# A change to a kernel

A Trainium2 kernel in Tile. Each change is traced through the code before it is run; then its result is given, and at the end why.

## The inputs

From the reference program:

~~~python
D_MODEL = 1024
BATCH = 1
SEQ = 512
DEPTH = 2
D_FF = 2816
N_HEADS = 16
N_KV_GROUPS = 2
HEADS_PER_GROUP = N_HEADS // N_KV_GROUPS
HEAD_DIM = 64
CMP_LEN = 32
CMP_STRIDE = 16
CMP_HIDDEN = 256
SEL_LEN = 64
N_SELECT = 16
WINDOW = 512
Q_BLOCK = 128
POOL_WINDOWS = (2, 4, 8, 16)
POOL_GROUP_DIM = 128
POOL_WIDTH = len(POOL_WINDOWS) * POOL_GROUP_DIM
N_BRANCHES = 2
Q_WIDTH = N_HEADS * HEAD_DIM
KV_WIDTH = N_KV_GROUPS * HEAD_DIM
N_NSA_GATES = 3 * N_HEADS
IN_SPLITS = (Q_WIDTH, KV_WIDTH, KV_WIDTH, KV_WIDTH, KV_WIDTH, KV_WIDTH, KV_WIDTH,
             N_NSA_GATES, POOL_WIDTH, N_BRANCHES * D_MODEL)
IN_WIDTH = sum(IN_SPLITS)
RMS_EPS = 1e-6
ALIBI_MAX_BIAS = 8.0
kernel_name = "hybrid_pool_nsa_macaron_gated"
_drawn_inputs = setup_inputs
def setup_inputs(seed: int = 0) -> dict:
    key = jax.random.key(seed)
    ks = jax.random.split(key, 24)
    def dense(k, shape, fan_in):
        return jax.random.normal(k, shape, jnp.float32) * (fan_in ** -0.5)
    def gain(k, shape):
        return 1.0 + 0.01 * jax.random.normal(k, shape, jnp.float32)
    L = DEPTH
    return {
        "x": jax.random.normal(ks[0], (BATCH, SEQ, D_MODEL), jnp.float32),
        "ffn1_norm": gain(ks[1], (L, D_MODEL)),
        "ffn1_w_gate": dense(ks[2], (L, D_MODEL, D_FF), D_MODEL),
        "ffn1_w_up": dense(ks[3], (L, D_MODEL, D_FF), D_MODEL),
        "ffn1_w_down": dense(ks[4], (L, D_FF, D_MODEL), D_FF),
        "mix_norm": gain(ks[5], (L, D_MODEL)),
        "w_in": dense(ks[6], (L, D_MODEL, IN_WIDTH), D_MODEL),
        "cmp_pos": 0.1 * jax.random.normal(ks[7], (L, CMP_LEN, HEAD_DIM), jnp.float32),
        "cmp_k_w1": dense(ks[8], (L, CMP_LEN * HEAD_DIM, CMP_HIDDEN), CMP_LEN * HEAD_DIM),
        "cmp_k_w2": dense(ks[9], (L, CMP_HIDDEN, HEAD_DIM), CMP_HIDDEN),
        "cmp_v_w1": dense(ks[10], (L, CMP_LEN * HEAD_DIM, CMP_HIDDEN), CMP_LEN * HEAD_DIM),
        "cmp_v_w2": dense(ks[11], (L, CMP_HIDDEN, HEAD_DIM), CMP_HIDDEN),
        "pool_w": dense(ks[12], (L, len(POOL_WINDOWS), POOL_GROUP_DIM, POOL_GROUP_DIM), POOL_GROUP_DIM),
        "pool_scale": 1.0 + 0.1 * jax.random.normal(ks[13], (L, POOL_WIDTH), jnp.float32),
        "w_branch_pool": dense(ks[14], (L, POOL_WIDTH, D_MODEL), POOL_WIDTH),
        "w_branch_nsa": dense(ks[15], (L, Q_WIDTH, D_MODEL), Q_WIDTH),
        "w_out": dense(ks[16], (L, D_MODEL, D_MODEL), D_MODEL),
        "ffn2_norm": gain(ks[17], (L, D_MODEL)),
        "ffn2_w_gate": dense(ks[18], (L, D_MODEL, D_FF), D_MODEL),
        "ffn2_w_up": dense(ks[19], (L, D_MODEL, D_FF), D_MODEL),
        "ffn2_w_down": dense(ks[20], (L, D_FF, D_MODEL), D_FF),
        "final_norm": gain(ks[21], (D_MODEL,)),
    }
def setup_inputs(seed=0):
    import zlib
    import numpy as np
    out = dict(_drawn_inputs(seed))
    spreads = {}
    factors = {'ffn1_norm': 8.0,
     'mix_norm': 7.584,
     'cmp_pos': 2.876,
     'ffn2_norm': 8.0,
     'final_norm': 5.479}
    for name, (base, spread) in spreads.items():
        noise = np.random.default_rng([zlib.crc32(name.encode()), seed]).standard_normal(out[name].shape)
        drawn = base * np.exp(spread * noise) if base else spread * noise
        out[name] = __import__('jax').numpy.asarray(drawn.astype(out[name].dtype))
    for name, factor in factors.items():
        out[name] = (out[name] * factor).astype(out[name].dtype)
    return out
~~~

## The kernel

This version passes the check below.

~~~python
from contextlib import ExitStack
import numpy as np
import concourse.bacc as _bacc
import concourse.bass as bass
import concourse.tile as tile
from concourse import mybir
from concourse.bass_utils import run_bass_kernel_spmd
from concourse.masks import make_identity
F32 = mybir.dt.float32
F32R = mybir.dt.float32r
AF = mybir.ActivationFunctionType
ALU = mybir.AluOpType
AX = mybir.AxisListType
P = 128
T = 512
TB = T // P
D = 1024
ND = D // P
DEPTH = 2
NFF = 2816 // P
H = 16
G = 2
DH = 64
NCMP = 31
EPS = 1e-6
MASKED = 1e30
OFF_KC, OFF_KS, OFF_KW, OFF_GATE = 1024, 1280, 1536, 1792
OFF_POOL, OFF_GP, OFF_GA = 1840, 2352, 3376
SLOPES = [float(np.float32(2.0 ** (-(h + 1) / 2))) for h in range(H)]
BANKS = {"mm": 2, "sc": 2, "pt": 3, "pv": 1}
FF_CHUNKS = ((0, 8), (8, 8), (16, 6))
ROWS = {"ffn1_norm": 0, "mix_norm": 16, "ffn2_norm": 32, "final_norm": 48,
        "pool_scale": 56, "cmp_pos": 64}
N_ROWS = 96
def f32(ap):
    return ap.bitcast(F32)
def bc(ap, axis, n):
    return ap.unsqueeze(axis).broadcast_to(
        list(ap.shape[:axis]) + [n] + list(ap.shape[axis:])
    )
class Trunk:
    def __init__(self, ctx, tc, io):
        self.tc, self.nc, self.io = tc, tc.nc, io
        self.dx = {}
        self.sb = ctx.enter_context(tc.tile_pool(name="sb", bufs=1))
        self.ps = ctx.enter_context(
            tc.tile_pool(name="ps", bufs=2, space=bass.MemoryType.PSUM)
        )
        self.dr = ctx.enter_context(
            tc.tile_pool(name="dr", bufs=1, space=bass.MemoryType.DRAM)
        )
    def unit(self, tag, bufs, dt=F32, name=None, shape=(P, T)):
        return self.sb.tile(list(shape), dt, tag=tag, bufs=bufs, name=name or tag)
    def whole(self, shape, name, bufs=1):
        n = int(np.prod(shape[1:]))
        t = self.unit(name, bufs, F32, name, (P, -(-n // 64) * 64))[:, :n]
        return t if len(shape) == 2 else t.rearrange("p (a b) -> p a b", a=shape[1])
    def s(self, name="s"):
        return self.unit("s", 5, F32, name)
    def pr(self, name="pr"):
        return self.unit("pr", 5, F32R, name)
    def big(self, dt, name):
        return self.unit("A", 3, dt, name, (P, 8, T))
    def sm(self, w, name="sm"):
        return self.unit("sm", 12, F32, name, (P, w))
    def bank(self, tag):
        return self.ps.tile([P, T], F32, tag=tag, bufs=BANKS[tag], name="ps_" + tag)
    def load(self, src, kt, cols):
        raw = self.unit("wr", 3, F32, "wr", (P, 2048))
        v = raw[:, : kt * cols].rearrange("p (k c) -> p k c", k=kt)
        self.nc.sync.dma_start(v, src.rearrange("(k p) c -> p k c", p=P))
        return v
    def wsplit(self, v):
        a, b = v.shape[1], v.shape[2]
        out = []
        for nm in ("wh", "wl"):
            t = self.unit("w", 6, F32R, nm, (P, 1024))
            out.append(t[:, : a * b].rearrange("p (a b) -> p a b", a=a))
        hi, lo = out
        self.split(hi, lo, v)
        return hi, lo
    def split(self, hi, lo, src):
        self.nc.scalar.activation(hi, src, AF.Copy)
        self.nc.vector.tensor_sub(lo, src, f32(hi))
    def mm3(self, out, terms, first=True, last=True):
        n = len(terms)
        for i, (lh, ll, rh, rl) in enumerate(terms):
            self.nc.tensor.matmul(out, lh, rh, start=first and i == 0, stop=False)
            self.nc.tensor.matmul(out, lh, rl, start=False, stop=False)
            self.nc.tensor.matmul(out, ll, rh, start=False,
                                  stop=last and i == n - 1)
    def proj(self, tag, w, act):
        out = self.bank(tag)
        hi, lo = w
        self.mm3(
            out,
            [(hi[:, k], lo[:, k], act[k][0], act[k][1]) for k in range(hi.shape[1])],
        )
        return out
    def constants(self):
        nc, io = self.nc, self.io
        const = self.whole
        self.ident = const((P, P), "ident")
        make_identity(nc, self.ident)
        self.ones = const((P, P), "ones")
        nc.vector.memset(self.ones, 1.0)
        small = const((P, 64), "small")
        self.mhalf, self.qcol, self.block = (small[:, a:b] for a, b in ((0, 4), (4, 12), (12, 14)))
        nc.vector.memset(self.mhalf, -0.5)
        self.cols = const((P, N_ROWS), "cols")
    def load_columns(self, names):
        nc, io = self.nc, self.io
        rows = self.s("rows")[:, :P]
        r0 = min(ROWS[nm] for nm in names)
        n = 0
        for nm in names:
            src = io[nm]
            if nm == "cmp_pos":
                src = src.rearrange("l (a b) c -> (l a) (b c)", b=2)
            elif nm == "final_norm":
                src = src.rearrange("(k c) -> k c", c=P)
            else:
                src = src.rearrange("l (k c) -> (l k) c", c=P)
            r = ROWS[nm] - r0
            n = max(n, r + src.shape[0])
            nc.scalar.dma_start(rows[r : r + src.shape[0]], src)
        pt = self.bank("pv")
        nc.tensor.transpose(pt[:, :n], rows[:n], self.ident[:n, :n])
        nc.vector.tensor_copy(self.cols[:, r0 : r0 + n], pt[:, :n])
    def constants2(self):
        nc = self.nc
        const = self.whole
        self.dist = const((P, T), "dist")
        nc.gpsimd.iota(self.dist, pattern=[[-1, T]], base=384, channel_multiplier=1,
                       allow_small_or_imprecise_dtypes=True)
        nc.gpsimd.affine_select(out=self.dist, in_=self.dist, pattern=[[-1, T]],
                                compare_op=ALU.is_ge, fill=MASKED, base=384,
                                channel_multiplier=1)
        self.distc = const((P, T), "distc")
        for j in range(4):
            sl = self.distc[32 * j : 32 * j + 32]
            nc.gpsimd.iota(sl, pattern=[[1, T]], base=-31, channel_multiplier=-16,
                           allow_small_or_imprecise_dtypes=True)
            nc.gpsimd.affine_select(out=sl, in_=sl, pattern=[[1, T]],
                                    compare_op=ALU.is_ge, fill=MASKED, base=-31,
                                    channel_multiplier=-16)
        for h in range(H):
            e = h % 2
            nc.gpsimd.memset(self.qcol[e * DH : e * DH + DH, h // 2 : h // 2 + 1],
                             -(DH ** -0.5) / SLOPES[h])
        nc.gpsimd.memset(self.block, 0.0)
        for j in range(4):
            nc.gpsimd.memset(self.block[32 * j : 32 * j + 32, j % 2 : j % 2 + 1], 1.0)
        self.ramp = const((P, 4, 16), "ramp")
        for g in range(4):
            for t in range(2 << g):
                nc.gpsimd.memset(self.ramp[:, g, t : t + 1],
                                 float(np.float32((2 << g) / (t + 1))))
    def gain(self, x, col):
        g = self.cols[:, col : col + 1]
        hi = self.unit("xg", 16, F32R, "xh")
        lo = self.unit("xg", 16, F32R, "xl")
        self.gained = (
            self.nc.scalar.activation(hi, x, AF.Copy, scale=g),
            self.nc.vector.scalar_tensor_tensor(lo, x, g, f32(hi), ALU.mult, ALU.subtract),
        )
        return hi, lo
    def norm_piece(self, d, x, row, split=True):
        nc = self.nc
        if d == 0:
            self.xnext = []
        if split:
            self.xnext.append(self.gain(x, row + d))
        if d == 0:
            self.acc = self.s("acc")
            nc.scalar.activation(self.acc, x, AF.Square)
        else:
            sq = self.s("sq")
            nc.scalar.activation(sq, x, AF.Square)
            nc.vector.tensor_add(self.acc, self.acc, sq)
        if d == ND - 1:
            self.xg, self.inv = self.xnext, None
    def stats(self):
        nc = self.nc
        st = self.bank("pv")
        for tb in range(TB):
            nc.tensor.matmul(st[:, 2 * tb : 2 * tb + 2], self.acc[:, tb * P : tb * P + P],
                             self.ones[:, :2], start=True, stop=True)
        self.inv_rms(st[:, : 2 * TB : 2])
        R = self.inv_rms_rows() if self.xg else None
        self.inv = (self.inv[0], R)
    @property
    def R(self):
        if self.inv is None:
            self.stats()
        return self.inv[1]
    @property
    def rcol(self):
        if self.inv is None:
            self.stats()
        return self.inv[0]
    def inv_rms(self, sums):
        v = self.sm(TB, "v")
        self.nc.vector.tensor_scalar(v, sums, 1.0 / D, EPS, ALU.mult, ALU.add)
        rcol = self.whole((P, TB), "rcol", 2)
        self.nc.gpsimd.tensor_tensor(rcol, v, self.mhalf, op=ALU.pow)
        self.inv = (rcol, None)
    def inv_rms_rows(self):
        nc = self.nc
        dg = self.s("dg").rearrange("p (b c) -> p b c", b=TB)
        nc.vector.tensor_mul(dg, bc(self.ident, 1, TB), bc(self.rcol, 2, P))
        rp = self.bank("pv")
        nc.tensor.matmul(rp, self.ones, dg.rearrange("p b c -> p (b c)"), start=True, stop=True)
        R = self.unit("R", 1, F32, "R")
        nc.vector.tensor_copy(R, rp)
        return R
    def run_steps(self, steps, nxt=0):
        fetches = [i for i, (f, _) in enumerate(steps) if f]
        for i, (_, run) in enumerate(steps):
            while nxt < len(fetches) and (nxt == 0 or fetches[nxt - 1] <= i):
                steps[fetches[nxt]][0]()
                nxt += 1
            run()
    def units(self, src, n, kt, cols, cut, use, rows=False, pre=None):
        steps = []
        per = (kt if rows else cols) // cut
        for b in range(n):
            box = {}
            for u in range(per):
                def fetch(b=b, u=u, box=box):
                    if u == 0:
                        box["raw"] = self.load(src(b), kt, cols)
                    raw, sl = box["raw"], slice(u * cut, u * cut + cut)
                    box[u] = self.wsplit(raw[:, sl] if rows else raw[:, :, sl])
                    if pre:
                        pre(b * per + u)
                def run(b=b, u=u, box=box):
                    use(b * per + u, box.pop(u))
                steps.append((fetch, run))
        return steps
    def ffn(self, wg, wu, wd, on_x):
        nc = self.nc
        steps = []
        for ci, (f0, nf) in enumerate(FF_CHUNKS):
            last = ci == len(FF_CHUNKS) - 1
            st = {"act": []}
            def cols(w, f0=f0):
                return lambda b: w[:, f0 * P + b * 256 : f0 * P + b * 256 + 256]
            def gate(i, w, st=st):
                g = self.proj("sc", w, self.xg)
                z = st[i] = self.s("z")
                nc.vector.tensor_mul(z, g, self.R)
                nc.scalar.activation(z, z, AF.Silu)
            def up(i, w, st=st):
                up = self.proj("pt", w, self.xg)
                if i % 4 == 0:
                    st["t"] = self.big(F32R, "act")
                z, u = st.pop(i), self.s("u")
                nc.vector.tensor_mul(u, up, self.R)
                nc.vector.tensor_mul(u, u, z)
                hi, lo = st["t"][:, i % 4], st["t"][:, 4 + i % 4]
                self.split(hi, lo, u)
                st["act"].append((hi, lo))
            def down(d, w, st=st, last=last):
                o = self.proj("mm", w, st["act"])
                x = self.x[d]
                nc.vector.scalar_tensor_tensor(x, o, 0.5, x, ALU.mult, ALU.add)
                if last:
                    on_x(d, x)
            g = self.units(cols(wg), nf // 2, 8, 256, P, gate)
            u = self.units(cols(wu), nf // 2, 8, 256, P, up)
            for i in range(0, nf, 2):
                steps += g[i : i + 2] + u[i : i + 2]
            steps += self.units(
                lambda b, f0=f0, nf=nf: wd[f0 * P : (f0 + nf) * P, b * 256 : b * 256 + 256],
                4, nf, 256, P, down)
        return steps
    def key_cmp_in(self, j, w):
        p = self.proj("mm", w, self.xg)
        xt = self.unit("pc", 2, F32, "Xc").rearrange("p (g t) -> p g t", g=G)
        for g in range(G):
            for par in range(2):
                rows = slice(g * DH, g * DH + DH)
                self.nc.vector.tensor_mul(xt[par * DH : par * DH + DH, g],
                                          p[rows, par::2], self.R[rows, par::2])
        self.Xc[j] = xt
    def keys(self, br, w):
        nc = self.nc
        p = self.proj("mm", w, self.xg)
        kk = self.s("kk")
        nc.vector.tensor_mul(kk, p, self.R)
        for g in range(G):
            same = slice(g * DH, g * DH + DH)
            other = slice(DH - g * DH, 2 * DH - g * DH)
            src, hi, lo = kk[same], self.KH[g], self.KL[g]
            nc.scalar.activation(hi[same, br], src, AF.Copy)
            nc.vector.tensor_sub(lo[same, br], src, f32(hi[same, br]))
            nc.scalar.activation(hi[other, br], src, AF.Copy)
            nc.vector.tensor_sub(lo[other, br], src, f32(hi[same, br]))
    def values(self, tb):
        nc = self.nc
        p = self.bank("mm")
        blk = slice(tb * P, tb * P + P)
        self.mm3(p[:, :304], [(xh[:, blk], xl[:, blk], self.wvh[:, k, :304],
                               self.wvl[:, k, :304]) for k, (xh, xl) in enumerate(self.xg)])
        pv = p[:, :256].rearrange("p (a c) -> p a c", a=4)
        r = self.rcol[:, tb : tb + 1]
        nc.scalar.activation(self.V[:, tb, :, 0], pv, AF.Copy, scale=r)
        nc.vector.scalar_tensor_tensor(self.V[:, tb, :, 1], pv, r,
                                       f32(self.V[:, tb, :, 0]), ALU.mult, ALU.subtract)
        nc.scalar.activation(self.gates[:, tb], p[:, 256:304], AF.Sigmoid, scale=r)
    def key_value_steps(self, l):
        nc = self.nc
        w_in = self.io["w_in"][l]
        self.Xc = [None, None]
        box = {}
        def fetch_kv(br):
            off = (OFF_KS, OFF_KW)[br]
            if br == 0:
                self.wvh, self.wvl = self.big(F32R, "wvh"), self.big(F32R, "wvl")
            raw = self.load(w_in[:, off : off + 256], 8, 256)
            box[br] = self.wsplit(raw[:, :, :P])
            c = slice(br * P, br * P + P)
            self.split(self.wvh[:, :, c], self.wvl[:, :, c], raw[:, :, P:])
            if br == 1:
                gr = self.s("gr")[:, : 8 * 48].rearrange("p (k c) -> p k c", k=8)
                nc.sync.dma_start(
                    gr, w_in[:, OFF_GATE : OFF_GATE + 48].rearrange("(k p) c -> p k c", p=P))
                self.split(self.wvh[:, :, 256:304], self.wvl[:, :, 256:304], gr)
        def run_kv(br):
            if br == 0:
                self.KH = [self.unit("K", 4, F32R, "KH", (P, 2, T)) for _ in range(G)]
                self.KL = [self.unit("K", 4, F32R, "KL", (P, 2, T)) for _ in range(G)]
            self.keys(br, box.pop(br))
        def run_v(tb):
            if tb == 0:
                self.V = self.unit("V", 1, F32R, "V", (P, TB, 4, 2, DH))
                self.gates = self.unit("gates", 1, F32, "gates", (P, TB, 48))
            self.values(tb)
        steps = self.units(lambda b: w_in[:, OFF_KC : OFF_KC + 256], 1, 8, 256, P, self.key_cmp_in)
        steps += [(lambda br=br: fetch_kv(br), lambda br=br: run_kv(br)) for br in range(2)]
        steps += [(None, lambda tb=tb: run_v(tb)) for tb in range(TB)]
        return steps
    def compress_steps(self, l, which):
        nc, io = self.nc, self.io
        w1 = io[("cmp_k_w1", "cmp_v_w1")[which]][l]
        w2 = io[("cmp_k_w2", "cmp_v_w2")[which]][l]
        pos = self.cols[:, ROWS["cmp_pos"] + 16 * l : ROWS["cmp_pos"] + 16 * l + 16]
        st = {}
        def blocks(i):
            X = self.Xc[which]
            bl = self.s("bl")[:, :256].rearrange("p (k m) -> p k m", k=4)
            nc.vector.memset(bl[:, :, 62:], 0.0)
            b4 = bl[:, :, :62].rearrange("p k (g n) -> p k g n", g=G)
            for g in range(G):
                src = bass.AP(tensor=X.tensor, offset=X[:, g, 4 * i : 4 * i + 1].offset,
                              ap=[list(X.ap[0]), [1, 4], [8, NCMP]])
                nc.vector.tensor_add(b4[:, :, g], src, bc(pos[:, 4 * i : 4 * i + 4], 2, NCMP))
            hl = self.pr("blk").rearrange("p (k r m) -> p k r m", k=4, r=2)
            self.split(hl[:, :, 0], hl[:, :, 1], bl)
            st[i] = hl.rearrange("p k r m -> p k (r m)")
        def use(i, w):
            if i == 0:
                st["hid"] = self.bank("sc")
            bl = st.pop(i)
            for k in range(4):
                for part in range(2):
                    nc.tensor.matmul(st["hid"][:, :256], bl[:, k], w[part][:, k],
                                     start=i + k + part == 0, stop=i == 3 and k == 3 and part == 1)
        steps = self.units(lambda b: w1[b * 1024 : b * 1024 + 1024], 2, 8, 256, 4, use, rows=True,
                           pre=blocks)
        steps.append((None, lambda: self.compress_out(w2, st["hid"], which)))
        return steps
    def compress_out(self, w2, hid, which):
        nc = self.nc
        hs = self.s("hs")[:62, :256]
        nc.scalar.activation(hs, hid[64:126, :256], AF.Copy)
        nc.vector.tensor_add(hs, hid[:62, :256], hs)
        nc.scalar.activation(hs, hs, AF.Gelu_apprx_tanh)
        tp = self.bank("pt")
        for c in range(2):
            nc.tensor.transpose(tp[:, c * 62 : c * 62 + 62], hs[:, c * P : c * P + P],
                                self.ident[:62, :62])
        w2r = self.s("w2r")[:, :128].rearrange("p (c d) -> p c d", c=2)
        nc.sync.dma_start(w2r, w2.rearrange("(c p) d -> p c d", p=P))
        w2h, w2l = self.pr("w2h"), self.pr("w2l")
        if which == 0:
            hh, hl = self.pr("hh")[:, :124], self.pr("hl")[:, :124]
            self.split(hh, hl, tp[:, :124])
            w2h, w2l = (w[:, :256].rearrange("p (c r d) -> p c r d", c=2, r=2)
                        for w in (w2h, w2l))
            self.split(w2h, w2l, bc(w2r, 2, 2))
            kp = self.bank("pv")
            self.mm3(kp[:, :62], [
                (w2h[:, c].rearrange("p r d -> p (r d)"), w2l[:, c].rearrange("p r d -> p (r d)"),
                 hh[:, c * 62 : c * 62 + 62], hl[:, c * 62 : c * 62 + 62]) for c in range(2)])
            self.Kc = []
            for g in range(G):
                kc = self.unit("Kc", 2, F32R, "Kc", (P, 2, 224))
                nc.gpsimd.memset(f32(kc), 0.0)
                self.split(kc[:, 0, 96:127], kc[:, 1, 96:127], kp[:, g * NCMP : g * NCMP + NCMP])
                self.Kc.append(kc)
            return
        hh, hl = (self.pr(n).rearrange("p (a j n) -> p a j n", a=4, j=4) for n in ("hh", "hl"))
        nc.gpsimd.memset(f32(hh), 0.0)
        nc.gpsimd.memset(f32(hl), 0.0)
        src = bc(tp[:, :124].rearrange("p (a n) -> p a n", a=4), 2, 4)
        for a in range(4):
            self.split(hh[:, a, :, :NCMP], hl[:, a, :, :NCMP], src[:, a])
        w2h, w2l = (w[:, :128].rearrange("p (c d) -> p c d", c=2) for w in (w2h, w2l))
        self.split(w2h, w2l, w2r)
        self.Vc = []
        for g in range(G):
            vp = self.bank("pv")
            self.mm3(vp[:, :DH], [
                (hh[:, 2 * c + g].rearrange("p j n -> p (j n)"),
                 hl[:, 2 * c + g].rearrange("p j n -> p (j n)"), w2h[:, c], w2l[:, c])
                for c in range(2)])
            vm = self.s("vm")[:, :128].rearrange("p (j d) -> p j d", j=2)
            nc.vector.tensor_mul(vm, bc(vp[:, :DH], 1, 2), bc(self.block, 2, DH))
            vc = self.unit("Vc", 2, F32R, "Vc", (P, 2, 2, DH))
            self.split(vc[:, :, 0], vc[:, :, 1], vm)
            self.Vc.append(vc)
    def pool_weights(self, l):
        nc = self.nc
        pw = self.s("pw").rearrange("p (g c) -> p g c", g=4)
        nc.sync.dma_start(pw, self.io["pool_w"][l].rearrange("g c d -> c g d"))
        self.pwh, self.pwl = (self.wvh[:, i : i + 4, 384:] for i in (0, 4))
        self.split(self.pwh, self.pwl, pw)
        self.mixed = self.big(F32R, "mixed")
    def pool_unit(self, l, g, w):
        nc = self.nc
        if g == 0:
            self.pool_weights(l)
        p = self.proj("mm", w, self.xg)
        u = self.s("u")
        nc.vector.tensor_mul(u, p, self.R)
        a = u
        for st in range(g + 1):
            sh = 1 << st
            b = self.s("win")
            nc.vector.tensor_copy(b[:, :sh], a[:, :sh])
            nc.vector.tensor_add(b[:, sh:], a[:, sh:], a[:, : T - sh])
            a = b
        n = 2 << g
        nc.vector.tensor_mul(a[:, :n], a[:, :n], self.ramp[:, g, :n])
        nc.vector.scalar_tensor_tensor(a, a, 1.0 / n, u, ALU.mult, ALU.subtract)
        dh, dl = self.pr("dh"), self.pr("dl")
        self.split(dh, dl, a)
        self.delta[g] = (dh, dl)
    def pool_mix(self, l, g):
        nc = self.nc
        dh, dl = self.delta.pop(g)
        p = self.bank("mm")
        self.mm3(p, [(self.pwh[:, g], self.pwl[:, g], dh, dl)])
        sc = self.cols[:, ROWS["pool_scale"] + 4 * l + g : ROWS["pool_scale"] + 4 * l + g + 1]
        hi, lo = self.mixed[:, g], self.mixed[:, 4 + g]
        nc.scalar.activation(hi, p, AF.Copy, scale=sc)
        nc.vector.scalar_tensor_tensor(lo, p, sc, f32(hi), ALU.mult, ALU.subtract)
    def query_unit(self, m, w):
        nc = self.nc
        p = self.proj("mm", w, self.xg)
        qn = self.s("qn")
        nc.vector.scalar_tensor_tensor(qn, p, self.qcol[:, m : m + 1], self.R, ALU.mult, ALU.mult)
        for e in range(2):
            q = self.unit("x", 8, F32R, "q")
            me, other = slice(e * DH, e * DH + DH), slice(DH - e * DH, 2 * DH - e * DH)
            nc.scalar.activation(q[me], qn[me], AF.Copy)
            nc.vector.tensor_sub(q[other], qn[me], f32(q[me]))
            self.qs[2 * m + e] = q
    def cmp_probs(self, qd):
        nc = self.nc
        kc = self.Kc[qd // 2]
        sp = self.bank("sc")
        for j in range(4):
            for part in range(2):
                nc.tensor.matmul(sp, kc[:, part, 96 - 32 * j : 224 - 32 * j], self.qs[4 * qd + j],
                                 start=j + part == 0, stop=j == 3 and part == 1)
        st = self.s("st")
        nc.vector.tensor_add(st, sp, self.distc)
        tp = self.bank("pt")
        for qb in range(TB):
            nc.tensor.transpose(tp[:, qb * P : qb * P + P], st[:, qb * P : qb * P + P], self.ident)
        t3 = tp.rearrange("p (a n) -> p a n", n=32)
        m = self.sm(16, "mc")
        nc.vector.tensor_reduce(m, t3, axis=AX.X, op=ALU.min)
        nc.vector.tensor_scalar(m, m, 1e20, None, ALU.min)
        e = self.s("ec")
        e3 = e.rearrange("p (a n) -> p a n", n=32)
        nc.vector.tensor_sub(e3, t3, bc(m, 2, 32))
        for j in range(4):
            ej = e3[:, j::4]
            nc.scalar.activation(ej, ej, AF.Exp, scale=-SLOPES[4 * qd + j])
        c = self.sm(16, "cc")
        nc.vector.tensor_reduce(c, e3, axis=AX.X, op=ALU.add)
        nc.vector.tensor_scalar(c, c, 1e-30, None, ALU.max)
        nc.vector.reciprocal(c, c)
        c3 = c.rearrange("p (b j) -> p b j", j=4)
        nc.vector.tensor_mul(c3, c3, self.gates[:, :, 12 * qd : 12 * qd + 12 : 3])
        nc.gpsimd.tensor_mul(e3, e3, bc(c, 2, 32))
        tp = self.bank("pt")
        for qb in range(TB):
            nc.tensor.transpose(tp[:, qb * P : qb * P + P], e[:, qb * P : qb * P + P], self.ident)
        self.pc[qd] = []
        for e in range(2):
            pc = self.unit("pc", 2, F32R, "pc")
            me, other = slice(e * DH, e * DH + DH), slice(DH - e * DH, 2 * DH - e * DH)
            nc.scalar.activation(pc[me], tp[me], AF.Copy)
            nc.vector.tensor_sub(pc[other], tp[me], f32(pc[me]))
            self.pc[qd].append(pc)
    def head_probs(self, h):
        nc = self.nc
        g, q = h // 8, self.qs.pop(h)
        m, c = self.sm(8, "m"), self.sm(8, "c")
        probs = self.probs[h] = {}
        def slot():
            i = self.tpos % 16
            self.tpos += 1
            return self.tbuf[i // 8][:, i % 8]
        def softmax_num(t, sp, i, nk):
            nc.vector.tensor_tensor_reduce(t, sp, self.dist[:, T - nk :], SLOPES[h], 3e38,
                                           ALU.add, ALU.min, m[:, i : i + 1])
            nc.scalar.activation(t, t, AF.Exp, scale=-1.0, bias=m[:, i : i + 1],
                                 accum_out=c[:, i : i + 1])
        for qb in range(TB):
            nk = P * (qb + 1)
            qq = q[:, qb * P : qb * P + P]
            if qb < 2:
                sp = self.bank("sc")[:, : 2 * nk]
                for i, K in enumerate((self.KH[g], self.KL[g])):
                    nc.tensor.matmul(sp, qq, K[:, :, :nk], start=i == 0, stop=i == 1)
                t2 = slot()[:, : 2 * nk].rearrange("p (r k) -> p r k", r=2)
                s2 = sp.rearrange("p (r k) -> p r k", r=2)
                for br in range(2):
                    softmax_num(t2[:, br], s2[:, br], 2 * qb + br, nk)
                    probs[qb, br] = t2[:, br]
            else:
                for br in range(2):
                    sp = self.bank("sc")[:, :nk]
                    for i, K in enumerate((self.KH[g], self.KL[g])):
                        nc.tensor.matmul(sp, qq, K[:, br, :nk], start=i == 0, stop=i == 1)
                    t = slot()[:, :nk]
                    softmax_num(t, sp, 2 * qb + br, nk)
                    probs[qb, br] = t
            ci = c[:, 2 * qb : 2 * qb + 2]
            nc.vector.reciprocal(ci, ci)
            nc.vector.tensor_mul(ci, ci, self.gates[:, qb, 3 * h + 1 : 3 * h + 3])
            for br in range(2):
                t = probs[qb, br]
                nc.vector.tensor_scalar(t, t, ci[:, br : br + 1], None, ALU.mult)
    def head_out(self, h):
        nc = self.nc
        g, probs = h // 8, self.probs.pop(h)
        ops = []
        for br in range(2):
            for kbs in ((0,), (1,), (2, 3)):
                tp = self.bank("pt")
                w, place = 0, []
                for kb in kbs:
                    place.append((kb, w))
                    for qb in range(kb, TB):
                        nc.tensor.transpose(tp[:, w : w + P],
                                            probs[qb, br][:, kb * P : kb * P + P], self.ident)
                        w += P
                ph, pl = self.pr("ph"), self.pr("pl")
                self.split(ph[:, :w], pl[:, :w], tp[:, :w])
                for kb, w0 in place:
                    n = T - kb * P
                    for pp in (ph, pl):
                        ops.append((self.V[:, kb, 2 * br + g].rearrange("p a d -> p (a d)"),
                                    pp[:, w0 : w0 + n], n))
        ops.append((self.Vc[g][:, h % 2].rearrange("p a d -> p (a d)"),
                    self.pc[h // 4][h % 4 // 2], T))
        out = self.bank("pv")
        for i, (lhsT, rhs, n) in enumerate(ops):
            nc.tensor.matmul(out[:, T - n :], lhsT, rhs, start=i == 0, stop=i == len(ops) - 1)
        tmp = self.s("otmp")
        nc.scalar.activation(tmp[:DH], out[DH:], AF.Copy)
        r = (h % 2) * DH
        nc.vector.tensor_add(self.o[r : r + DH, h // 2], out[:DH], tmp[:DH])
    def mixer(self, l, on_x):
        nc, io = self.nc, self.io
        w_in = io["w_in"][l]
        def scratch(name):
            return self.dr.tile([ND, P, T], F32, tag=f"{name}{l}", name=f"{name}{l}")
        dx, dP, dB, dA = (scratch(n) for n in ("dx", "dP", "dB", "dA"))
        self.dx[l] = dx
        self.qs, self.pc, self.probs, self.delta = {}, {}, {}, {}
        def win(off):
            return lambda b: w_in[:, off + b * 256 : off + b * 256 + 256]
        def gate_to(dst):
            def use(d, w):
                p = self.proj("mm", w, self.xg)
                z = self.s("z")
                nc.vector.tensor_mul(z, p, self.R)
                nc.sync.dma_start(dst[d], z)
            return use
        def branch_pool(i, w):
            mixed = [(self.mixed[:, g], self.mixed[:, 4 + g]) for g in range(4)]
            for j in range(2):
                c = slice(j * P, j * P + P)
                p = self.proj("mm", (w[0][:, :, c], w[1][:, :, c]), mixed)
                z = self.s("bp")
                nc.scalar.activation(z, p, AF.Copy)
                nc.sync.dma_start(dB[2 * i + j], z)
        def pairs(off, use):
            return self.units(win(off), 4, 8, 256, P, use)
        q = pairs(0, self.query_unit)
        gp, ga = pairs(OFF_GP, gate_to(dP)), pairs(OFF_GA, gate_to(dA))
        u = self.units(win(OFF_POOL), 2, 8, 256, P, lambda g, w: self.pool_unit(l, g, w))
        bp = self.units(lambda b: io["w_branch_pool"][l][:, b * T : b * T + T], 2, 4, T, 256,
                        branch_pool)
        steps = self.key_value_steps(l)
        ck, cv = self.compress_steps(l, 0), self.compress_steps(l, 1)
        mix = [(None, lambda g=g: self.pool_mix(l, g)) for g in range(4)]
        steps += [ck[0], u[0], ck[1], u[1], ck[2], mix[0], u[2], ck[3], mix[1], u[3], cv[0],
                  mix[2], q[0], cv[1], ck[4], mix[3], q[1], cv[2], bp[0], cv[3], bp[1], cv[4],
                  bp[2]]
        def start():
            self.tbuf, self.tpos = [self.big(F32, "tbuf") for _ in range(2)], 0
            self.o = self.big(F32, "o")
        steps += [bp[3], (None, start)]
        fill = [gp[0:1] + q[2:3], gp[1:2] + q[3:4], gp[2:3], gp[3:4],
                gp[4:5] + q[4:5], gp[5:6] + q[5:6], gp[6:7], gp[7:8],
                ga[0:1] + q[6:7], ga[1:2] + q[7:8], ga[2:3], ga[3:4],
                ga[4:5], ga[5:6], ga[6:7], ga[7:8]]
        for h in range(H):
            if h % 4 == 0:
                steps.append((None, lambda h=h: self.cmp_probs(h // 4)))
            steps.append((None, lambda h=h: self.head_probs(h)))
            if h:
                steps.append((None, lambda h=h: self.head_out(h - 1)))
            steps += fill[h]
        steps.append((None, lambda: self.head_out(H - 1)))
        oh, merged, streams, nx = [], [], {}, [None] * ND
        box = {}
        def split_out():
            for k in range(ND):
                hi, lo = self.unit("xg", 16, F32R, "oh"), self.unit("xg", 16, F32R, "ol")
                self.split(hi, lo, self.o[:, k])
                oh.append((hi, lo))
            box["mh"], box["ml"] = self.big(F32R, "mh"), self.big(F32R, "ml")
        steps.append((None, split_out))
        def pre_nsa(d):
            tiles = [self.s(n) for n in ("sA", "sP", "bP")]
            for t, src in zip(tiles, (dA, dP, dB)):
                nc.sync.dma_start(t, src[d])
            for t in tiles[:2]:
                nc.scalar.activation(t, t, AF.Sigmoid)
            nc.gpsimd.tensor_mul(tiles[2], tiles[2], tiles[1])
            streams[d] = tiles
        def branch_nsa(d, w):
            p = self.proj("mm", w, oh)
            sA, _, mP = streams.pop(d)
            nc.vector.tensor_mul(sA, p, sA)
            nc.vector.tensor_add(sA, sA, mP)
            hi, lo = box["mh"][:, d], box["ml"][:, d]
            self.split(hi, lo, sA)
            merged.append((hi, lo))
        def pre_out(d):
            nx[d] = self.unit("x", 8, F32, "x")
            nc.sync.dma_start(nx[d], dx[d])
        def out(d, w):
            p = self.proj("mm", w, merged)
            nc.vector.tensor_add(nx[d], p, nx[d])
            on_x(d, nx[d])
            if d == ND - 1:
                self.x = nx
        def cols(name):
            return lambda b: io[name][l][:, b * 256 : b * 256 + 256]
        steps += self.units(cols("w_branch_nsa"), 4, 8, 256, P, branch_nsa, pre=pre_nsa)
        steps += self.units(cols("w_out"), 4, 8, 256, P, out, pre=pre_out)
        return steps
    def run(self):
        nc, io = self.nc, self.io
        xin = self.big(F32, "xin").rearrange("p k t -> p (k t)").rearrange(
            "p (b c) -> p b c", b=TB)
        self.constants()
        self.load_columns(["ffn1_norm"])
        steps = self.steps()
        for i in range(4):
            nc.sync.dma_start(
                xin[:, :, i * 256 : i * 256 + 256],
                io["x"][0, :, i * 256 : i * 256 + 256].rearrange("(b p) c -> p b c", p=P),
            )
            if i == 1:
                steps[0][0]()
        self.x, self.xg = [], []
        tps = []
        for d in range(ND):
            tp = self.bank(("mm", "sc", "pt", "mm", "sc", "pt", "pt", "pv")[d])
            for tb in range(TB):
                nc.tensor.transpose(tp[:, tb * P : tb * P + P],
                                    xin[:, tb, d * P : d * P + P], self.ident)
            self.xg.append(self.gain(tp, ROWS["ffn1_norm"] + d))
            tps.append(tp)
        ms = self.sm(TB, "ms")
        sq = self.big(F32, "sq").rearrange("p k t -> p (k t)")[:, :D]
        with self.tc.issue_after(self.gained[0].ins), self.tc.issue_after(self.gained[1].ins):
            for d, tp in enumerate(tps):
                xt = self.unit("x", 8, F32, "x")
                if d in (1, 4, 7):
                    nc.scalar.activation(xt, tp, AF.Copy)
                else:
                    nc.vector.tensor_copy(xt, tp)
                self.x.append(xt)
            steps[1][0]()
            for tb in range(TB):
                nc.scalar.activation(sq, xin[:, tb], AF.Square, accum_out=ms[:, tb : tb + 1])
            steps[2][0]()
        self.inv_rms(ms)
        self.inv = (self.inv[0], self.inv_rms_rows())
        self.load_columns(["mix_norm", "ffn2_norm", "final_norm", "pool_scale", "cmp_pos"])
        self.constants2()
        self.run_steps(steps, 3)
        self.stats()
        for d in range(ND):
            g = ROWS["final_norm"] + d
            nc.vector.tensor_scalar(self.x[d], self.x[d], self.cols[:, g : g + 1], None, ALU.mult)
        ot = [self.big(F32, "ot").rearrange("p k t -> p (k t)") for _ in range(2)]
        for tb in range(TB):
            row = ot[tb // 2][:, (tb % 2) * D : (tb % 2) * D + D]
            r = self.rcol[:, tb : tb + 1]
            for i in range(2):
                tp = self.bank(("mm", "sc", "pt", "mm", "sc", "pt", "pt", "mm")[2 * tb + i])
                for j in range(4):
                    nc.tensor.transpose(tp[:, j * P : j * P + P],
                                        self.x[4 * i + j][:, tb * P : tb * P + P], self.ident)
                dst = row[:, i * T : i * T + T]
                if i == 0:
                    nc.scalar.activation(dst, tp, AF.Copy, scale=r)
                else:
                    nc.vector.tensor_scalar(dst, tp, r, None, ALU.mult)
                nc.sync.dma_start(io["out"][0, tb * P : tb * P + P, i * T : i * T + T], dst)
    def steps(self):
        io = self.io
        steps = []
        for l in range(DEPTH):
            final = l == DEPTH - 1
            def to_mix(d, x, l=l):
                self.norm_piece(d, x, ROWS["mix_norm"] + 8 * l)
                self.nc.sync.dma_start(self.dx[l][d], x)
            def to_ffn2(d, x, l=l):
                self.norm_piece(d, x, ROWS["ffn2_norm"] + 8 * l)
            def to_next(d, x, l=l, final=final):
                self.norm_piece(d, x, ROWS["ffn1_norm"] + 8 * (l + 1), split=not final)
            f1, f2 = ([io[f"{n}_w_{m}"][l] for m in ("gate", "up", "down")]
                      for n in ("ffn1", "ffn2"))
            steps += self.ffn(*f1, to_mix) + self.mixer(l, to_ffn2) + self.ffn(*f2, to_next)
        return steps
def trunk(tc, io):
    with ExitStack() as ctx:
        Trunk(ctx, tc, io).run()
def kernel(**inputs):
    arrays = {n: np.ascontiguousarray(a) for n, a in inputs.items()}
    nc = _bacc.Bacc("TRN2", target_bir_lowering=False, num_devices=1)
    io = {
        n: nc.dram_tensor(f"in_{n}_dram", a.shape, mybir.dt.from_np(a.dtype),
                          kind="ExternalInput").ap()
        for n, a in arrays.items()
    }
    io["out"] = nc.dram_tensor("out_0_dram", arrays["x"].shape,
                               mybir.dt.from_np(arrays["x"].dtype), kind="ExternalOutput").ap()
    with tile.TileContext(nc) as tc:
        trunk(tc, io)
    r = run_bass_kernel_spmd(nc, [{f"in_{n}_dram": a for n, a in arrays.items()}], core_ids=[0])
    return r.results[0]["out_0_dram"]
~~~

## The check

Each version is built for the chip and then run in the instruction-level simulator with its race detector on. The run must end, and the outputs must be finite and agree with the reference within bounds. A version can fail by a data race, a semaphore race, a deadlock, NaN or inf, wrong values, a read of memory that it has not written, or a refusal by the build. The simulator fills memory that was never written with NaN and refuses most reads of bytes that still belong to an earlier tile. Tile gives a tile its slot at its first write; tiles of one tag take their slots in the order in which the code first writes them, while other ready work may be reordered; a deadlock over slots is found when the kernel is built. The race detector takes semaphore waits and drains, with what follows from them, as order. Queue order serves between TensorE's matmuls and transposes, except in the row-tile case below; on another engine it does not order a compute instruction's write after an earlier compute instruction's read, whatever the distance. It also counts as data races, when nothing orders them, two engines on one PSUM bank and 32-partition quadrant, reads included; two matmuls from different row tiles of one tiling mode into one bank and quadrant; and two Pool instructions in which different Q7 cores both read or both write the same 16 partitions, the cores being counted from each operand's start partition. A wait on an engine's compute instruction covers its earlier compute instructions. Most reads of SBUF or PSUM bytes last written under another tensor's name are refused, padding included.

## Change 1, to the kernel above

~~~diff
--- before.py
+++ after.py
@@ -27,7 +27,7 @@
 OFF_KC, OFF_KS, OFF_KW, OFF_GATE = 1024, 1280, 1536, 1792
 OFF_POOL, OFF_GP, OFF_GA = 1840, 2352, 3376
 SLOPES = [float(np.float32(2.0 ** (-(h + 1) / 2))) for h in range(H)]
-BANKS = {"mm": 2, "sc": 2, "pt": 3, "pv": 1}
+BANKS = {"mm": 2, "sc": 3, "pt": 2, "pv": 1}
 FF_CHUNKS = ((0, 8), (8, 8), (16, 6))
 ROWS = {"ffn1_norm": 0, "mix_norm": 16, "ffn2_norm": 32, "final_norm": 48,
         "pool_scale": 56, "cmp_pos": 64}
@@ -396,9 +396,12 @@
                  hh[:, c * 62 : c * 62 + 62], hl[:, c * 62 : c * 62 + 62]) for c in range(2)])
             self.Kc = []
             for g in range(G):
-                kc = self.unit("Kc", 2, F32R, "Kc", (P, 2, 224))
+                kc = self.unit("Kc", 2, F32R, "Kc", (P, 2, 192))
                 nc.gpsimd.memset(f32(kc), 0.0)
-                self.split(kc[:, 0, 96:127], kc[:, 1, 96:127], kp[:, g * NCMP : g * NCMP + NCMP])
+                for e in range(2):
+                    rows, c = slice(e * DH, e * DH + DH), 64 + 32 * e
+                    self.split(kc[rows, 0, c : c + NCMP], kc[rows, 1, c : c + NCMP],
+                               kp[rows, g * NCMP : g * NCMP + NCMP])
                 self.Kc.append(kc)
             return
         hh, hl = (self.pr(n).rearrange("p (a j n) -> p a j n", a=4, j=4) for n in ("hh", "hl"))
@@ -462,20 +465,15 @@
         p = self.proj("mm", w, self.xg)
         qn = self.s("qn")
         nc.vector.scalar_tensor_tensor(qn, p, self.qcol[:, m : m + 1], self.R, ALU.mult, ALU.mult)
-        for e in range(2):
-            q = self.unit("x", 8, F32R, "q")
-            me, other = slice(e * DH, e * DH + DH), slice(DH - e * DH, 2 * DH - e * DH)
-            nc.scalar.activation(q[me], qn[me], AF.Copy)
-            nc.vector.tensor_sub(q[other], qn[me], f32(q[me]))
-            self.qs[2 * m + e] = q
+        qh, ql = (self.unit("x", 8, F32R, n) for n in ("qh", "ql"))
+        self.split(qh, ql, qn)
+        self.qs[m] = qh, ql
     def cmp_probs(self, qd):
         nc = self.nc
         kc = self.Kc[qd // 2]
         sp = self.bank("sc")
-        for j in range(4):
-            for part in range(2):
-                nc.tensor.matmul(sp, kc[:, part, 96 - 32 * j : 224 - 32 * j], self.qs[4 * qd + j],
-                                 start=j + part == 0, stop=j == 3 and part == 1)
+        self.mm3(sp, [(kc[:, 0, 64 - 64 * e : 192 - 64 * e], kc[:, 1, 64 - 64 * e : 192 - 64 * e],
+                       *self.qs[2 * qd + e]) for e in range(2)])
         st = self.s("st")
         nc.vector.tensor_add(st, sp, self.distc)
         tp = self.bank("pt")
@@ -508,46 +506,49 @@
             nc.scalar.activation(pc[me], tp[me], AF.Copy)
             nc.vector.tensor_sub(pc[other], tp[me], f32(pc[me]))
             self.pc[qd].append(pc)
-    def head_probs(self, h):
-        nc = self.nc
-        g, q = h // 8, self.qs.pop(h)
-        m, c = self.sm(8, "m"), self.sm(8, "c")
-        probs = self.probs[h] = {}
-        def slot():
-            i = self.tpos % 16
-            self.tpos += 1
-            return self.tbuf[i // 8][:, i % 8]
-        def softmax_num(t, sp, i, nk):
-            nc.vector.tensor_tensor_reduce(t, sp, self.dist[:, T - nk :], SLOPES[h], 3e38,
-                                           ALU.add, ALU.min, m[:, i : i + 1])
-            nc.scalar.activation(t, t, AF.Exp, scale=-1.0, bias=m[:, i : i + 1],
-                                 accum_out=c[:, i : i + 1])
+    def pair_probs(self, m):
+        nc = self.nc
+        g, (qh, ql) = m // 4, self.qs.pop(m)
+        KH, KL = self.KH[g], self.KL[g]
+        heads = []
+        for j in range(2):
+            h = 2 * m + j
+            probs = self.probs[h] = {}
+            heads.append((h, probs, self.sm(8, "m"), self.sm(8, "c")))
+            for br in range(2):
+                i = 4 * (m % 2) + 2 * j + br
+                chunk = self.tbuf[i // 3][:, i % 3 * 1280 : i % 3 * 1280 + 1280]
+                w = 0
+                for qb in range(TB):
+                    probs[qb, br] = chunk[:, w : w + P * (qb + 1)]
+                    w += P * (qb + 1)
+        def scores(qb, brs):
+            nk = P * (qb + 1)
+            sps = [self.bank("sc")[:, : len(brs) * nk].rearrange("p (r k) -> p r k", r=len(brs))
+                   for _ in range(2)]
+            for i, (q, K) in enumerate(((qh, KH), (qh, KL), (ql, KH))):
+                for j, sp in enumerate(sps):
+                    rows = slice(j * DH, j * DH + DH)
+                    nc.tensor.matmul(sp, q[rows, qb * P : qb * P + P],
+                                     K[rows, brs[0] : brs[-1] + 1, :nk], start=i == 0, stop=i == 2)
+            for r, br in enumerate(brs):
+                i = 2 * qb + br
+                for (h, probs, mi, c), sp in zip(heads, sps):
+                    t = probs[qb, br]
+                    nc.vector.tensor_tensor_reduce(t, sp[:, r], self.dist[:, T - nk :], SLOPES[h],
+                                                   3e38, ALU.add, ALU.min, mi[:, i : i + 1])
+                    nc.scalar.activation(t, t, AF.Exp, scale=-1.0, bias=mi[:, i : i + 1],
+                                         accum_out=c[:, i : i + 1])
         for qb in range(TB):
-            nk = P * (qb + 1)
-            qq = q[:, qb * P : qb * P + P]
-            if qb < 2:
-                sp = self.bank("sc")[:, : 2 * nk]
-                for i, K in enumerate((self.KH[g], self.KL[g])):
-                    nc.tensor.matmul(sp, qq, K[:, :, :nk], start=i == 0, stop=i == 1)
-                t2 = slot()[:, : 2 * nk].rearrange("p (r k) -> p r k", r=2)
-                s2 = sp.rearrange("p (r k) -> p r k", r=2)
-                for br in range(2):
-                    softmax_num(t2[:, br], s2[:, br], 2 * qb + br, nk)
-                    probs[qb, br] = t2[:, br]
-            else:
-                for br in range(2):
-                    sp = self.bank("sc")[:, :nk]
-                    for i, K in enumerate((self.KH[g], self.KL[g])):
-                        nc.tensor.matmul(sp, qq, K[:, br, :nk], start=i == 0, stop=i == 1)
-                    t = slot()[:, :nk]
-                    softmax_num(t, sp, 2 * qb + br, nk)
-                    probs[qb, br] = t
-            ci = c[:, 2 * qb : 2 * qb + 2]
-            nc.vector.reciprocal(ci, ci)
-            nc.vector.tensor_mul(ci, ci, self.gates[:, qb, 3 * h + 1 : 3 * h + 3])
-            for br in range(2):
-                t = probs[qb, br]
-                nc.vector.tensor_scalar(t, t, ci[:, br : br + 1], None, ALU.mult)
+            for brs in ((0, 1),) if qb < 2 else ((0,), (1,)):
+                scores(qb, brs)
+        for h, probs, _, c in heads:
+            nc.vector.reciprocal(c, c)
+            c3 = c.rearrange("p (b r) -> p b r", r=2)
+            nc.vector.tensor_mul(c3, c3, self.gates[:, :, 3 * h + 1 : 3 * h + 3])
+            for (qb, br), t in probs.items():
+                i = 2 * qb + br
+                nc.vector.tensor_scalar(t, t, c[:, i : i + 1], None, ALU.mult)
     def head_out(self, h):
         nc = self.nc
         g, probs = h // 8, self.probs.pop(h)
@@ -577,13 +578,17 @@
         tmp = self.s("otmp")
         nc.scalar.activation(tmp[:DH], out[DH:], AF.Copy)
         r = (h % 2) * DH
-        nc.vector.tensor_add(self.o[r : r + DH, h // 2], out[:DH], tmp[:DH])
+        if r == 0:
+            self.o = self.s("o")
+        nc.vector.tensor_add(self.o[r : r + DH], out[:DH], tmp[:DH])
+        if r and h < H - 1:
+            nc.sync.dma_start(self.dO[h // 2], self.o)
     def mixer(self, l, on_x):
         nc, io = self.nc, self.io
         w_in = io["w_in"][l]
         def scratch(name):
             return self.dr.tile([ND, P, T], F32, tag=f"{name}{l}", name=f"{name}{l}")
-        dx, dP, dB, dA = (scratch(n) for n in ("dx", "dP", "dB", "dA"))
+        dx, dP, dB, dA, dO = (scratch(n) for n in ("dx", "dP", "dB", "dA", "dO"))
         self.dx[l] = dx
         self.qs, self.pc, self.probs, self.delta = {}, {}, {}, {}
         def win(off):
@@ -617,8 +622,8 @@
                   mix[2], q[0], cv[1], ck[4], mix[3], q[1], cv[2], bp[0], cv[3], bp[1], cv[4],
                   bp[2]]
         def start():
-            self.tbuf, self.tpos = [self.big(F32, "tbuf") for _ in range(2)], 0
-            self.o = self.big(F32, "o")
+            self.tbuf = [self.big(F32, "tbuf").rearrange("p k t -> p (k t)") for _ in range(3)]
+            self.dO = dO
         steps += [bp[3], (None, start)]
         fill = [gp[0:1] + q[2:3], gp[1:2] + q[3:4], gp[2:3], gp[3:4],
                 gp[4:5] + q[4:5], gp[5:6] + q[5:6], gp[6:7], gp[7:8],
@@ -627,17 +632,23 @@
         for h in range(H):
             if h % 4 == 0:
                 steps.append((None, lambda h=h: self.cmp_probs(h // 4)))
-            steps.append((None, lambda h=h: self.head_probs(h)))
-            if h:
-                steps.append((None, lambda h=h: self.head_out(h - 1)))
+            if h % 2 == 0:
+                steps.append((None, lambda h=h: self.pair_probs(h // 2)))
+            if h > 1:
+                steps.append((None, lambda h=h: self.head_out(h - 2)))
             steps += fill[h]
-        steps.append((None, lambda: self.head_out(H - 1)))
+        for h in (H - 2, H - 1):
+            steps.append((None, lambda h=h: self.head_out(h)))
         oh, merged, streams, nx = [], [], {}, [None] * ND
         box = {}
         def split_out():
             for k in range(ND):
                 hi, lo = self.unit("xg", 16, F32R, "oh"), self.unit("xg", 16, F32R, "ol")
-                self.split(hi, lo, self.o[:, k])
+                o = self.o
+                if k < ND - 1:
+                    o = self.unit("x", 8, F32, "ob")
+                    nc.sync.dma_start(o, dO[k])
+                self.split(hi, lo, o)
                 oh.append((hi, lo))
             box["mh"], box["ml"] = self.big(F32R, "mh"), self.big(F32R, "ml")
         steps.append((None, split_out))
@@ -688,7 +699,7 @@
         self.x, self.xg = [], []
         tps = []
         for d in range(ND):
-            tp = self.bank(("mm", "sc", "pt", "mm", "sc", "pt", "pt", "pv")[d])
+            tp = self.bank(("mm", "sc", "pt", "mm", "sc", "pt", "sc", "pv")[d])
             for tb in range(TB):
                 nc.tensor.transpose(tp[:, tb * P : tb * P + P],
                                     xin[:, tb, d * P : d * P + P], self.ident)
~~~

### Trace

1. The diff, hunk by hunk.
 - `BANKS`: "sc" goes 2 to 3 and "pt" 3 to 2.
 - `Kc`: width 224 to 192, filled per 64-row half at columns 64 and 96.
 - `query_unit`: a full-height `qh, ql` pair per m on tag "x"; `self.qs` is keyed by m.
 - `cmp_probs`: one `mm3` of two terms.
 - `pair_probs` replaces `head_probs`: K=64 matmuls from row tiles 0 and 64 into two "sc" banks, with probabilities in eight 1280-wide chunks of three `tbuf`.
 - `head_out`: `self.o` becomes an "s" tile, stored to the DRAM tile `dO`.
 - `mixer`: `dO`, three `tbuf`, the step order, and `split_out` reloading through tag "x".
 - `run`: bank of d=6 from "pt" to "sc".

2. PSUM count: 2+3+2+1 = 8 banks, as before. The prologue keeps eight `tp` alive at once, under mm, sc, pt, mm, sc, pt, sc, pv: mm 2, sc 3, pt 2, pv 1. This fits exactly. The final loop's list still names "pt" three times, but each bank there is evacuated before its tag has to come round again, so two slots serve.

3. `Kc` columns. Rows 0-63 hold data at 64:95 and rows 64-127 at 96:127; the Pool memset wrote everything else. Term e=0 takes window 64:192: the low rows give output partitions 0-30 and the high rows 32-62. Term e=1 takes 0:128: low rows land at 64-94, high rows at 96-126. Highest index is 192, equal to the width. The old placement was head j at 32j, and `qs[2 * qd + e]` has head 4qd+2e in its low rows and the next head in its high rows. Is the right key under each half? `kp` came from `w2h` duplicated over `r=2`, so both halves carry the same compressed key. Placement agrees.

4. Terms of `mm3`: (kc hi, kc lo, qh, ql) gives hi·hi, hi·lo and lo·hi. The old form was the same for compressed keys. For `pair_probs` the old form also had lo·lo; dropping it is the approximation used by every `proj`, a second-order residue. Values stay within that precision.

5. Operands of `pair_probs`. `q[rows, qb*P:...]` and `K[rows, ...]` both start at partition 0 or both at 64. The Trainium skill (TensorE: Matmul & The Clock Gate) requires the row tile to match the operands' start partitions, with 0/32/64/96 allowed. `keys` writes `hi[same]`, `hi[other]`, `lo[same]` and `lo[other]` from the same `kk[same]`, so rows 0-63 and 64-127 of `KH[g]` both hold group g's key. Heads 2m and 2m+1 share group m//4. Output width: qb=0 gives 2·128, qb=1 gives 2·256=512, qb=3 gives 512: never above one bank.

6. Do two row tiles meet in one bank? Within one `scores`, j=0 writes only `sps[0]` and j=1 only `sps[1]`, distinct live tiles. Each bank has its own start at i=0 and stop at i=2, so no bits of one group are cleared by the other. Across calls, three slots rotate: A(j0), B(j1), then C(j0), A(j1). Bank A now changes from row tile 0 to row tile 64. TensorE queue order would not serve here; PSUM — Partial Sum Buffer in the Trainium skill says such writes in one bank and quadrant collide. Between them stands `tensor_tensor_reduce`, reading `sp[:, r]`: it waits for the i=2 matmul of that bank, and the slot's next writer waits for that read. A wait on that matmul covers the earlier two. So the old writes precede the new ones by a semaphore chain. The same holds with `cmp_probs` (read by `tensor_add`) and the FFN gate (read by `tensor_mul`).

7. Chunks. m even gives i=0..3, m odd 4..7. i=2 is `tbuf[0]` at 2560:3840, i=3 is `tbuf[1]` at 0, i=7 is `tbuf[2]` at 1280:2560. Inside: 128+256+384+512 = 1280. Pair 2 (h=4) rewrites pair 0's chunks; `head_out(0)` ran at h=2 and `head_out(1)` at h=3. Pair 1's chunks are read at h=4 and 5, rewritten at h=6. Last: pair 7 at h=14, outputs 14 and 15 after the loop. Transposes read block kb ≤ qb only, all written.

8. Statistics. All eight columns of `c` are filled through `accum_out` at i=2qb+br before `reciprocal(c, c)`. `c3` is [P,4,2] and the gate slice is [P,4,2]. Each pair takes four "sm" tiles and `cmp_probs` two, of twelve. Closed.

9. "pc" with two slots and "pt" now two: can this lock? At h=4, `cmp_probs(1)` writes pc e=0 into the slot freed by `head_out(1)`. Its pc e=1 needs `pc[0][1]`, read by `head_out(2)` (h=4) and `head_out(3)` (h=5), later in the code. Until then its second `tp` keeps one "pt" bank. `head_out(2)` and `(3)` need "pt" one at a time: transposes, `split` into `ph, pl`, release. One bank is left, and that suffices. They also need "pr", "pv" and "s", none held by the blocked copy. `pair_probs(2)` and fill[4], fill[5] use sc, sm, mm, x, s, wr and w. Other ready work may pass the blocked write, so no cycle forms; at h=8 and 12 the picture repeats.

10. Tag "s", five slots. `self.o` lives from the even to the odd `head_out`. At its tightest: the fetch at ga[7] calls `pre_nsa(0)`, leaving sA and bP held after sP is consumed. Then o of heads 14/15 makes three, `otmp` four. `split_out` reads that o at k=7, before `pre_nsa(1)` asks for three: 2+3 = 5. It fits exactly.

11. Tag "x", eight slots. qs 0..3 take eight tiles; q[4] in fill[4] needs qs[0], finished at h=0; q[5] needs qs[1], finished at h=2. `cmp_probs(1)` finds qs[2], qs[3] from fill[0], fill[1]. At `split_out` all pairs are popped, and seven `ob` tiles come before `pre_out`'s eight, each freed by its split.

12. `dO`: rows 0..6 are stored at h=1,3,…,13 (`r and h < H - 1`), each from an o written on both halves. `split_out` loads k=0..6 and takes k=7 from `self.o`. Does a DMA read bytes another DMA wrote with only a queue between? It is a tracked DRAM tile like `dx`, so the load gets a wait on the store. Closed.

13. Tag "A": three `tbuf` replace two plus `o`; `mh, ml` reuse slots after the last transposes. `mixed` is finished by bp[3], which precedes `start`. SBUF use falls by 512 bytes on each of two Kc slots.

14. Weighing. No step found a fault. The riskiest new access is an "sc" bank passing from row tile 0 to row tile 64, closed by `tensor_tensor_reduce(t, sp[:, r], ...)` between the two writers. Next is the thinner "pt" tag while `cmp_probs` waits for "pc", where one bank remains free. The forecast is that the version passes.

Verdict before the run: it passes the check (chance of passing: 85 in 100).

### Result

The version passed the check. It also gave the right result on a Trainium2 chip.

## Why change 1 passed

A near version deadlocked:

~~~text
DeadlockException: Deadlock detected!
Tile Kc_12346 (needed by I-12347, InstMemset from kernel.py::400) is waiting for a slot of tag 'Kc' (without tag= or offset=, a tile's tag is its name) of pool 'sb' (bufs=2); all of that tag's slots are held by Kc_3228, Kc_3234.
Tile ps_pt_153 (needed by I-154, InstMatmult from kernel.py::704) is waiting for a slot of tag 'pt' of pool 'ps' (bufs=2); all of that tag's slots are held by ps_pt_117, ps_pt_144.
Tile wr_455 (needed by I-456, InstDMACopy from kernel.py::71) is waiting for a slot of tag 'wr' (without tag= or offset=, a tile's tag is its name) of pool 'sb' (bufs=3); all of that tag's slots are held by wr_197, wr_387, wr_91.
[cut]
~~~

From that version to this one:

~~~diff
--- before.py
+++ after.py
@@ -589,5 +589,5 @@
         def scratch(name):
             return self.dr.tile([ND, P, T], F32, tag=f"{name}{l}", name=f"{name}{l}")
-        dx, dP, dB, dA, self.dO = (scratch(n) for n in ("dx", "dP", "dB", "dA", "dO"))
+        dx, dP, dB, dA, dO = (scratch(n) for n in ("dx", "dP", "dB", "dA", "dO"))
         self.dx[l] = dx
         self.qs, self.pc, self.probs, self.delta = {}, {}, {}, {}
@@ -624,4 +624,5 @@
         def start():
             self.tbuf = [self.big(F32, "tbuf").rearrange("p k t -> p (k t)") for _ in range(3)]
+            self.dO = dO
         steps += [bp[3], (None, start)]
         fill = [gp[0:1] + q[2:3], gp[1:2] + q[3:4], gp[2:3], gp[3:4],
@@ -641,5 +642,4 @@
         oh, merged, streams, nx = [], [], {}, [None] * ND
         box = {}
-        dO = self.dO
         def split_out():
             for k in range(ND):
@@ -647,5 +647,5 @@
                 o = self.o
                 if k < ND - 1:
-                    o = self.s("ob")
+                    o = self.unit("x", 8, F32, "ob")
                     nc.sync.dma_start(o, dO[k])
                 self.split(hi, lo, o)
@@ -700,5 +700,5 @@
         tps = []
         for d in range(ND):
-            tp = self.bank(("mm", "sc", "pt", "mm", "sc", "pt", "pt", "pv")[d])
+            tp = self.bank(("mm", "sc", "pt", "mm", "sc", "pt", "sc", "pv")[d])
             for tb in range(TB):
                 nc.tensor.transpose(tp[:, tb * P : tb * P + P],
~~~

The easiest place to break is the prologue. Every `tp` goes into `tps` and is read again by the `xt` copies, which `issue_after` places behind the last `gain`. So all eight banks are live together. The list `("mm", "sc", "pt", "mm", "sc", "pt", "sc", "pv")` asks for mm 2, sc 3, pt 2, pv 1, exactly the new `BANKS`.

The near version kept "pt" for d=6: three live tiles on two slots. Its message says so: `ps_pt_153`, needed by I-154, waits while `ps_pt_117` and `ps_pt_144` (likely d=2 and d=5) hold the tag. Their release needs the `xt` copies, which follow the gain of d=7. That gain likely waits in turn, because its "xg" tiles come after those of d=6. The `Kc` and `wr` waits are likely consequences. The deciding rule, that a tag's tile waits for a free slot, is in the message; the lifetimes come from the code.

A second protection is `self.dO = dO` inside `start`. `steps()` builds both layers before any runs. With `self.dO` assigned while `mixer` builds, layer 0's `head_out` would store into layer 1's tile, while `split_out` read layer 0's unwritten one (not run: the build stopped first).

The trace in hindsight. The forecast was right. Step 2 decided it: it counted eight live `tp` against the new banks, which the near version's message confirms as the critical count.
Step 4 is false in "The old form was the same for compressed keys": the old stacked `q` met both `kc` parts, giving four products, lo·lo included; now there are three, and the lost term is second-order.
Step 13 is false in "512 bytes on each of two Kc slots": 2·224·4 = 1792 becomes 2·192·4 = 1536, so 256 each, 512 together.
Step 12 checked rows and ordering of `dO` but not which layer's tile `self.dO` names when `head_out` runs.
The pass settles the doubts over tags "pc", "s" and "x".

To carry over. When slots move between PSUM tags, recount per tag every place that keeps many banks live at once, above all where `issue_after` delays the releasing reads. When steps are built for all layers before running, check that an attribute that holds one layer's tile and is read at run time is also set at run time.
